# A change to a kernel

A Trainium2 kernel in raw Bass. Each change is traced through the code before it is run; then its result is given, and at the end why.

## The inputs

From the reference program:

~~~python
D_MODEL = 1024
BATCH = 1
SEQ = 512
DEPTH = 2
N_MIXERS = 2
HEAD_DIM = 64
A_Q_HEADS = 12
A_KV_HEADS = 4
A_GROUP = A_Q_HEADS // A_KV_HEADS
WINDOW = 128
BLOCK = 128
SPAN = BLOCK + 2 * WINDOW
B_HEADS = 12
GRID_W = 64
NB_ROWS_MAX = 8
NB_COLS = 16
MEM_HEADS = 4
MEM_LEN = 256
N_BUCKETS = 32
MAX_DISTANCE = 128
D_FF = -(-8 * D_MODEL // (3 * 256)) * 256
RMS_EPS = 1e-6
A_IN = (A_Q_HEADS + 2 * A_KV_HEADS + MEM_HEADS) * HEAD_DIM
B_IN = (3 * B_HEADS + MEM_HEADS) * HEAD_DIM
MIX_WIDTH = (A_Q_HEADS + MEM_HEADS) * HEAD_DIM
NEG = -1e30
DEPTH_2 = 1
DIL_GROUPS = ((128, 1), (512, 4), (2048, 16))
DIL_HEADS_PER_GROUP = 4
N_DIL_HEADS = DIL_HEADS_PER_GROUP * len(DIL_GROUPS)
N_SB_HEADS = 8
DIL_WIDTH = N_DIL_HEADS * HEAD_DIM
DIL_OUT_WIDTH = DIL_HEADS_PER_GROUP * HEAD_DIM
SB_WIDTH = N_SB_HEADS * HEAD_DIM
D_FF_2 = 4 * D_MODEL
NEG_INF = -1e30
IN_COLS = 3 * DIL_WIDTH + 3 * SB_WIDTH + 2 * D_MODEL
_drawn_inputs = setup_inputs
def setup_inputs(seed=0):
    out = dict(first_inputs(seed))
    for name, value in second_inputs(seed + 1).items():
        if name != "x":
            out[name + "_2"] = value
    return out
def setup_inputs(seed=0):
    import zlib
    import numpy as np
    out = dict(_drawn_inputs(seed))
    spreads = {}
    factors = {'sink_a': 8.0,
     'norm_mix_g_2': 8.0,
     'b_gate_2': 8.0,
     'norm_mlp_g_2': 5.097,
     'norm_final_g_2': 2.895}
    for name, (base, spread) in spreads.items():
        noise = np.random.default_rng([zlib.crc32(name.encode()), seed]).standard_normal(out[name].shape)
        drawn = base * np.exp(spread * noise) if base else spread * noise
        out[name] = __import__('jax').numpy.asarray(drawn.astype(out[name].dtype))
    for name, factor in factors.items():
        out[name] = (out[name] * factor).astype(out[name].dtype)
    return out
~~~

## The kernel

This version passes the check below. Parts that the changes do not touch are left out, as marked.

~~~python
import math
from contextlib import ExitStack
import numpy as np
import concourse.bass as bass
from concourse import mybir
P = 128
D = 1024
S = 512
DC = D // P
HD = 64
MEM = 256
FF = 2816
FC = FF // P
GRID = 64
# ... lines 15 to 18 left out
N_SB = 8
# ... lines 20 to 23 left out
    def __init__(self, loops, tiles, width=S):
        self.loops, self.tiles, self.width = loops, tiles, width
        self.units = [u for tile in tiles for u in tile]
        assert loops == 1 or (len(self.units) % 4 == 0 and len(tiles) % 4 == 0)
def program(nc, t, out):
    F32, F32R = mybir.dt.float32, mybir.dt.float32r
    ALU, ACT, AX = mybir.AluOpType, mybir.ActivationFunctionType, mybir.AxisListType
# ... lines 31 to 39 left out
    w_out = [square(t["w_out"][0]), square(t["w_out"][1])]
# ... lines 41 to 57 left out
    with ExitStack() as ctx:
        at = [(nc.sbuf_base + 31) // 32 * 32]
        def place(name, shape, dt=F32, offset=None):
            size = 4 * int(np.prod(shape[1:]))
            if offset is None:
                offset = at[0]
                at[0] += (size + 31) // 32 * 32
            return nc.alloc_sbuf_tensor_at(name, shape, dt, offset=offset)
        xT = place("xT", [P, DC, S])
        h_hi = place("h_hi", [P, DC, S], F32R)
        h_lo_at = at[0]
        h_lo = place("h_lo", [P, DC, S], F32R)
# ... lines 70 to 74 left out
        K = 1024
# ... lines 76 to 81 left out
        v_buf = place("v_buf", [P, 4, 768], F32, high)
        prob = place("prob", [P, 3, 1280], F32, high + 12 * K)
# ... lines 84 to 90 left out
        f_in_big = place("f_in_big", [P, DC, S], F32, low)
        y_buf = place("y_buf", [P, DC, S], F32, low)
        bias = place("bias", [P, 2, 1280])
# ... lines 94 to 99 stand in the diff
        col = place("col", [P, 4])
        col_mem = place("col_mem", [P, 2])
        mk = place("mk", [P, 2, 2, MEM])
        mv = place("mv", [P, 2, 2, 256])
        ident = place("ident", [P, P])
# ... lines 105 to 108 left out
        zero_bias = place("zero_bias", [P, MEM])
        grid_mask = place("grid_mask", [P, GRID])
        gains = place("gains", [P, N_GAINS])
# ... lines 112 to 120 stand in the diff
        toeplitz = place("toeplitz", [N_HEADS, S], F32, high + 17 * K)
        assert at[0] <= nc.sbuf_usable_end, at[0]
        ps = [ctx.enter_context(nc.psum_tensor(f"bank{i}", [P, 512], F32)) for i in range(8)]
        def sem(name):
            return ctx.enter_context(nc.semaphore(name))
        w_loaded = [sem(f"w_loaded{i}") for i in range(4)]
        w_hi_done, w_split, unit_done = sem("w_hi_done"), sem("w_split"), sem("unit_done")
        acc_read_act, merged = sem("acc_read_act"), sem("merged")
        consts_in, mem_in, table_in = sem("consts_in"), sem("mem_in"), sem("table_in")
        x_in = [sem("x_in0"), sem("x_in1")]
        consts_set = sem("consts_set")
        sq_done, sq_pooled, sq_summed = sem("sq_done"), sem("sq_pooled"), sem("sq_summed")
        ln_done, rstd_done, col_ready, col_read = sem("ln_done"), sem("rstd_done"), sem("col_ready"), sem("col_read")
        h_hi_done, h_ready = sem("h_hi_done"), sem("h_ready")
        x_ready, t_pool, t_dve = sem("x_ready"), sem("t_pool"), sem("t_dve")
        acc_read_dve = sem("acc_read_dve")
        act_done, prod_done, a_hi_done, a_ready = sem("act_done"), sem("prod_done"), sem("a_hi_done"), sem("a_ready")
        table_mm, table_set, table_out = sem("table_mm"), sem("table_set"), sem("table_out")
# ... lines 139 to 145 stand in the diff
        l_set, l_masked, c_ready, a_exp = sem("l_set"), sem("l_masked"), sem("c_ready"), sem("a_exp")
        y_ready, y_out = sem("y_ready"), sem("y_out")
        ON_PE = [True, True, False, True, False, True, False, True, False, True, False, False]
        summed_before = [sum(DC if pe else 1 for pe in ON_PE[:n]) for n in range(len(ON_PE) + 1)]
        pooled_before = [2 + (DC - 1) * sum(not pe for pe in ON_PE[:n]) for n in range(len(ON_PE) + 1)]
# ... lines 151 to 156 left out
        def job(head, qtile, q_chunk, half, pieces, vs, o, first, last, head_no):
            j = Job()
            j.head, j.qtile, j.q, j.half = head, qtile, q_chunk, half
            j.pieces, j.vs, j.o, j.first, j.last, j.head_no = pieces, vs, o, first, last, head_no
            j.width = sum(p["width"] for p in pieces)
            return j
        def rows(half):
            return slice(64 * half, 64 * half + 64)
        def mem_jobs(layer, head_no):
            jobs = []
            for m in range(4):
                half, c = m % 2, m // 2
# ... lines 169 to 175 stand in the diff
            return jobs
        def window_jobs():
            jobs = []
            for h in range(N_HEADS):
                half, c, kv, slot = h % 2, h // 2, h // 3, h % 2
                for i in range(4):
                    lo_t, hi_t = max(0, i - 1), min(3, i + 1)
                    keys = P * (hi_t - lo_t + 1)
                    if hi_t == i + 1:
                        b0, first_key, sink = 1 + P * (lo_t - i + 1), 0, keys
                    else:
                        b0, first_key, sink = 0, 1, 0
# ... lines 188 to 195 stand in the diff
            return jobs + mem_jobs(0, N_HEADS)
        def grid_jobs():
            jobs = []
            for h in range(N_HEADS):
                half, c, slot = h % 2, h // 2, h % 2
                for i in range(4):
# ... lines 202 to 208 stand in the diff
            return jobs + mem_jobs(1, N_HEADS)
        def dilated_jobs():
            jobs = []
            for s in range(4):
                half, slot = s % 2, s % 2
                for i in range(4):
                    pieces, vs, col = [], [], 0
                    for g in range(3):
                        c = (4 * g + s) // 2
                        lo_t = max(0, i - 1) if g == 0 else 0
                        keys = P * (i + 1 - lo_t)
                        b0 = P * (lo_t + 3 - i) + (-256 if g == 0 else 256 + 512 * (g - 1))
                        pieces.append(dict(k=k2_buf[rows(half), c, P * lo_t:P * lo_t + keys],
# ... lines 222 to 234 stand in the diff
        @block.sync
        def _(sp):
            for half in range(2):
                part = slice(4 * half, 4 * half + 4)
                sp.dma_start(xT[:, part, :], t["xT"][:, part, :]).then_inc(x_in[half], 16)
            unit = [0]
            def load(base, per_pass, q, j, src, size):
# ... lines 242 to 244 left out
                sp.dma_start(w_raw[:, u % 4, :size], src).then_inc(w_loaded[u % 4], 16)
            def dense(st):
                n = len(st.units)
                def body(q):
                    for j, (src, _, chunks) in enumerate(st.units):
                        load(unit[0], n, q, j, src(q).rearrange("p c j -> p (c j)"), chunks * P)
                if st.loops == 1:
                    body(0)
                else:
                    with sp.Fori(0, st.loops) as q:
                        body(q)
                unit[0] += n * st.loops
            def values(w, groups):
                for g in range(groups):
                    for half in range(2):
                        load(unit[0], 0, 0, 0, w[g][half].rearrange("p c j -> p (c j)"), DC * P)
                        unit[0] += 1
# ... lines 262 to 363 left out
        def _(act):
# ... lines 365 to 385 left out
            def dense(st, read=lambda q, k, done: None, more=True):
                n, base = len(st.units), unit[0]
                def body(q, skip=0):
                    j = 0
                    for k, tile in enumerate(st.tiles):
                        for _ in tile:
                            last = j == n - 1
                            if (more or not last) and j >= skip:
                                size = DC * P if last else st.units[j + 1][2] * P
                                w_hi_of(base, n, q, j + 1, size)
                            j += 1
                        read(q, k, base + n * q + j)
                first = 0
                if st.loops == 1 or ahead[0] > base + 1:
                    body(0, ahead[0] - base - 1)
                    first = 1
                if first < st.loops:
                    with act.Fori(first, st.loops) as q:
                        body(q)
                unit[0] += n * st.loops
                ahead[0] = unit[0] + 1
                side[0] += 1
            def values(groups, read):
                for g in range(groups):
                    for _ in range(2):
                        w_hi_of(unit[0], 0, 0, 1, DC * P)
                        unit[0] += 1
                    ahead[0] = unit[0] + 1
                    read(g, unit[0])
                    side[0] += 1
            def bank(k):
                return ps[4 * (side[0] % 2) + k % 4]
# ... lines 418 to 425 left out
            def squares(n, c, slot, src, width=S):
                square(n, c, src)
                nc.scalar.activation(sq[:, slot, :width], src, ACT.Square).then_inc(sq_done, 1)
            def lead(n, c, slot, src, dst, gain, width=S):
                nc.scalar.activation(dst, src, ACT.Copy, scale=gains[:, bass.ds(gain, 1)]).then_inc(h_hi_done, 1)
                squares(n, c, slot, src, width)
            def statistic(n, dst, width=S, b=0):
# ... lines 433 to 437 left out
                total = ps[4 * ((side[0] + 1) % 2) + b]
                nc.scalar.activation(dst[:, :width], total[:, :width], ACT.Ln, bias=eps[:, 0:1],
                                     scale=1.0 / D).then_inc(ln_done, 1)
                act.wait_ge(ln_done, n + 1)
                nc.scalar.activation(dst[:, :width], dst[:, :width], ACT.Exp, scale=-0.5).then_inc(rstd_done, 1)
            def read_f(n, f, gain):
                def read(q, k, done):
                    act.wait_ge(unit_done, done)
                    c = 4 * q + k
                    squares(n, c, k % 2, bank(k)[:, :])
                    nc.scalar.activation(chunk(f, c), bank(k)[:, :], ACT.Copy,
                                         scale=gains[:, bass.ds(c + gain, 1)]).then_inc(acc_read_act, 1)
                return read
            def columns(k_at, dst, n):
                def read(q, k, done):
                    if k == k_at:
                        cols[0] += 1
                        act.wait_ge(col_ready, cols[0])
                        nc.scalar.activation(dst[:, :n], ps[4 * ((side[0] + 1) % 2) + 2][:, :n], ACT.Copy).then_inc(col_read, 1)
                        if n == 4 and cols[0] == 1:
                            cols[0] += 1
                            act.wait_ge(col_ready, cols[0])
                            nc.scalar.activation(col_mem[:, :], ps[4 * ((side[0] + 1) % 2) + 3][:, :2],
                                                 ACT.Copy).then_inc(col_read, 1)
                return read
# ... lines 463 to 478 stand in the diff
                        if d >= 2:
                            act.wait_ge(pv_done, pv[0] + d - 1)
                        buf = pt_buf(d)
                        tile = 0
# ... lines 483 to 500 stand in the diff
            act.wait_ge(consts_in, 96)
            act.wait_ge(consts_set, 3)
            for c in range(DC):
                if c % 4 == 0:
                    act.wait_ge(x_in[c // 4], 16)
                lead(0, c, c % 2, xT[:, c, :], h_hi[:, c, :], G_MIX_PRE + c)
# ... lines 507 to 512 left out
            def mem_values(layer):
                def read(g, done):
                    act.wait_ge(unit_done, done)
                    for kt in range(2):
                        nc.scalar.activation(mv[:, layer, kt, :], bank(kt)[:, :256], ACT.Copy,
                                             scale=col_mem[:, kt:kt + 1]).then_inc(acc_read_act, 1)
                return read
            def read_values(g, done):
                act.wait_ge(unit_done, done)
# ... lines 522 to 535 stand in the diff
                if k % 2 == 0:
                    act.wait_ge(acc_read_dve, n_dve[0] + 4 * q + k + 1)
                    nc.scalar.activation(act_out[:, p, :], act_out[:, p, :], ACT.Silu).then_inc(act_done, 1)
                else:
                    act.wait_ge(prod_done, n_prod[0] + pair + 1)
                    nc.scalar.copy(chunk(a_hi, pair), raw[:, p, :]).then_inc(a_hi_done, 1)
            for layer in range(2):
                if layer:
                    for c in range(DC):
                        act.wait_ge(x_ready, n_x[0] - DC + c + 1)
                        lead(5, c, c % 2, xT[:, c, :], h_hi[:, c, :], G_MIX_PRE + 8 + c)
                    split_ahead()
                    statistic(5, rstd)
                dense((proj_a, proj_b)[layer], columns(4, col, 4))
                n_dve[0] += (6 + 8 + 2, 14)[layer]
                if layer == 0:
                    dense(mem_k[0])
                    values(1, mem_values(0))
                    n_dve[0] += 2
                    n_act[0] += 2
                    act.wait_ge(unit_done, unit[0])
# ... lines 557 to 564 stand in the diff
                    n_dve[0] += 2
                    n_act[0] += 2
                softmax_jobs(attention[layer], h_hi)
                for inner in range(2):
                    n = 2 + 4 * layer + 2 * inner
                    act.wait_ge(sq_summed, summed_before[n])
                    dense((w_out, down)[inner][layer], read_f(n, (f_in_big, f_in_h)[inner],
                                                              (G_MIX_POST, G_FFN_POST)[inner] + 8 * layer))
                    n_act[0] += DC
# ... lines 574 to 590 left out
            pt_buf = lambda d: (pt0_2, pt1)[d % 2]
# ... lines 592 to 663 left out
        def _(dve):
# ... lines 665 to 674 left out
            def dense(st, read=lambda q, k, done: None, more=True):
                n, base = len(st.units), unit[0]
                def body(q, skip=0):
                    j = 0
                    for k, tile in enumerate(st.tiles):
                        for _ in tile:
                            last = j == n - 1
                            if (more or not last) and j >= skip:
                                w_lo_of(base, n, q, j + 1, DC * P if last else st.units[j + 1][2] * P)
                            j += 1
                        read(q, k, base + n * q + j)
                first = 0
                if st.loops == 1 or ahead[0] > base + 1:
                    body(0, ahead[0] - base - 1)
                    first = 1
                if first < st.loops:
                    with dve.Fori(first, st.loops) as q:
                        body(q)
                unit[0] += n * st.loops
                ahead[0] = unit[0] + 1
                side[0] += 1
            def values(groups):
                for _ in range(2 * groups):
                    w_lo_of(unit[0], 0, 0, 1, DC * P)
                    unit[0] += 1
                ahead[0] = unit[0] + 1
                side[0] += groups
            def bank(k):
                return ps[4 * (side[0] % 2) + k % 4]
            def chunk(tensor, c):
                return tensor[:, bass.ds(c, 1), :].rearrange("p o s -> p (o s)")
            def trail(c, src, dst_hi, dst_lo, gain):
                dve.wait_ge(h_hi_done, n_h[0] + c + 1)
                nc.vector.scalar_tensor_tensor(dst_lo, src, gains[:, bass.ds(gain, 1)], dst_hi.bitcast(F32),
                                               ALU.mult, ALU.subtract).then_inc(h_ready, 1)
            def add_normed(n, f, gain):
                dve.wait_ge(rstd_done, n + 1)
                for c in range(DC + 1):
                    if c < DC:
# ... lines 714 to 716 left out
                        else:
                            nc.vector.tensor_tensor(f[:, c, :], f[:, c, :], rstd[:, :], ALU.mult).then_inc(t_dve, 1)
                            n_td[0] += 1
                            dve.wait_ge(t_dve, n_td[0])
                        nc.vector.tensor_tensor(xT[:, c, :], xT[:, c, :], f[:, c, :], ALU.add).then_inc(x_ready, 1)
                    if c:
                        trail(c - 1, xT[:, c - 1, :], h_hi[:, c - 1, :], h_lo[:, c - 1, :], gain + c - 1)
# ... lines 724 to 729 left out
            def read_qk(q_tiles, dst):
                def read(q, k, done):
                    dve.wait_ge(unit_done, done)
                    scale = HD ** -0.5 if k in q_tiles else 1.0
                    nc.vector.scalar_tensor_tensor(dst(k), bank(k)[:, :], scale, rstd[:, :], ALU.mult,
                                                   ALU.mult).then_inc(acc_read_dve, 1)
# ... lines 736 to 742 stand in the diff
                            dve.wait_ge(bias_in[j.slot], 16 * bias_loads(j))
                            if phase[0] < 2:
                                dve.wait_ge(bias_set, bias_sets(j))
                        if s >= 3:
                            dve.wait_ge(t_ready, turned(jobs, s - 3))
                        for k, p in enumerate(j.pieces):
                            dve.wait_ge(s_ready, masked[0] + 1)
                            if k:
                                dve.wait_ge(s_masked, masked[0])
# ... lines 752 to 789 stand in the diff
                return (6 * 0 + j.head // 2 + 1, 6 + 2 * (j.head // 2 + 1), 18 + j.head // 2 + 1)[phase[0]]
            def bias_sets(j):
                return (2 * (j.head + 1), 24 + j.head + 1)[phase[0]]
            dve.wait_ge(table_mm, 1)
            nc.vector.tensor_tensor(toeplitz[:, :], ps[0][:N_HEADS, :], window[:, :], ALU.add).then_inc(table_set, 1)
# ... lines 795 to 797 left out
            for c in range(DC):
                trail(c, xT[:, c, :], h_hi[:, c, :], h_lo[:, c, :], G_MIX_PRE + c)
# ... lines 800 to 805 left out
            def read_proj_a(q, k, done):
                if 6 <= k < 8:
                    dve.wait_ge(unit_done, done)
                    for kv in range(2):
                        for half in range(2):
                            nc.vector.tensor_tensor(k_buf[rows(half), 2 * (k - 6) + kv, :], bank(k)[rows(kv), :],
                                                    rstd[rows(kv), :], ALU.mult).then_inc(acc_read_dve, 1)
                else:
                    read_qk(range(10), lambda k: q_buf[:, k if k < 6 else k - 2, :])(q, k, done)
            def read_mem_k(layer):
                def read(q, k, done):
                    dve.wait_ge(unit_done, done)
                    nc.vector.tensor_tensor(mk[:, layer, k, :], bank(k)[:, :MEM], rstd_mem[:, :],
                                            ALU.mult).then_inc(acc_read_dve, 1)
# ... lines 820 to 947 left out
        def _(pe):
# ... lines 949 to 952 left out
            def bank(k):
                return ps[4 * (side[0] % 2) + k % 4]
# ... lines 955 to 970 left out
            def dense(st, rhs, reads, wait_rhs=None, first_sems=(), on_chunk=None, hooks=None):
                n, base = len(st.units), unit[0]
                begin_side()
                for s, v in first_sems:
                    pe.wait_ge(s, v)
                def body(q):
                    j = 0
                    for k, tile in enumerate(st.tiles):
                        if k >= 4:
                            s, b, per, i = reads[k - 4]
                            pe.wait_ge(s, b + per * q + i + 1)
                        elif not isinstance(q, int):
                            s, b, per, i = reads[(len(st.tiles) - 4 + k) % len(reads)]
                            pe.wait_ge(s, b + per * q - per + i + 1)
                        acc = bank(k)[:, :st.width]
                        steps = [(x, c) for x, (_, _, m) in enumerate(tile) for c in range(m)]
                        for at_, (x, c) in enumerate(steps):
                            if c == 0:
                                u = base + j
                                pe.wait_ge(w_split, base + n * q + j + 1)
                            chunk = tile[x][1] + c
                            if wait_rhs is not None and k == 0 and isinstance(q, int):
                                wait_rhs(chunk)
                            hi, lo = rhs(chunk)
                            cols = slice(P * c, P * c + P)
                            w1, w2 = w_hi[:, u % 2, cols], w_lo[:, u % 2, cols]
                            end = at_ == len(steps) - 1
                            mm(acc, w1, hi, start=at_ == 0, stop=False)
                            mm(acc, w1, lo, start=False, stop=False)
                            last = mm(acc, w2, hi, start=False, stop=end)
                            if c == tile[x][2] - 1:
                                last.then_inc(unit_done, 1)
                                j += 1
                            if on_chunk and k == 0 and isinstance(q, int):
                                on_chunk(chunk)
                        if hooks and isinstance(q, int) and k in hooks:
                            hooks[k]()
                first = 0
                if st.loops == 1 or on_chunk or hooks:
                    body(0)
                    first = 1
                if first < st.loops:
                    with pe.Fori(first, st.loops) as q:
                        body(q)
                unit[0] += n * st.loops
            def act_reads(k, per=None):
                return [(acc_read_act, n_act[0], per or k, i) for i in range(k)]
            def values(groups, hi, lo, tiles, reads_per_group):
                for g in range(groups):
                    begin_side()
                    for half in range(2):
                        u = unit[0]
                        pe.wait_ge(w_split, u + 1)
                        for c in range(4):
                            cols = slice(256 * c, 256 * c + 256)
                            w1, w2 = w_hi[:, u % 2, cols], w_lo[:, u % 2, cols]
                            for kt in range(tiles):
                                keys = slice(P * kt, P * kt + P)
                                a1, a2 = hi[:, 4 * half + c, keys], lo[:, 4 * half + c, keys]
                                acc = bank(kt)[:, :256]
                                mm(acc, a1, w1, start=half == 0 and c == 0, stop=False)
                                mm(acc, a1, w2, start=False, stop=False)
                                last = mm(acc, a2, w1, start=False, stop=half == 1 and c == 3)
                        last.then_inc(unit_done, 1)
                        unit[0] += 1
                    end_side(act=reads_per_group)
# ... lines 1037 to 1044 left out
            def add_pooled(n):
# ... lines 1046 to 1050 left out
                mm(stat_bank()[:, :], ones[:, :], sq[:, 1, :], start=False, stop=True).then_inc(sq_summed, 1)
                n_norm[0] += 1
            def turn_rms(n, src, tiles, b):
                def turn():
                    pe.wait_ge(rstd_done, n + 1)
                    for kt in range(tiles):
                        last = mm(stat_bank(b)[:, kt:kt + 1], src[:, P * kt:P * kt + P], ident[:, 0:1],
                                  start=True, stop=True)
                    last.then_inc(col_ready, 1)
                    n_col[0] += 1
                return turn
            def wait_h(c):
                pe.wait_ge(h_ready, n_h[0] - DC + c + 1)
# ... lines 1064 to 1076 stand in the diff
                            if p["sink"] is not None:
                                last = mm(acc[:, p["sink"]:p["sink"] + 1], q, zero_bias[rows(j.half), 0:1],
                                          start=True, stop=True)
                            last.then_inc(s_ready, 1)
                            scored[0] += 1
# ... lines 1082 to 1095 stand in the diff
                    d = s - S_LAG_V
                    if 0 <= d < n:
# ... lines 1098 to 1112 stand in the diff
            pe.wait_ge(consts_set, 3)
            pe.wait_ge(sq_pooled, 2)
            pe.wait_ge(table_set, 1)
            def h(c):
                return h_hi[:, c, :], h_lo[:, c, :]
# ... lines 1118 to 1129 left out
            for layer in range(2):
# ... lines 1131 to 1133 left out
                reads = [(acc_read_dve, n_dve[0], 0, sum(counts[:i + 1]) - 1) for i in range(len(counts))]
                dense((proj_a, proj_b)[layer], h, reads, wait_h, on_chunk=lambda c: add_square(n, c),
                      hooks={0: mem_stat, 3: turn_both} if layer == 0 else {3: turn_rms(n, rstd, 4, 2)})
                end_side(dve=sum(counts))
                if layer == 0:
                    n_h[0] += DC
# ... lines 1140 to 1146 stand in the diff
                    end_side(dve=2)
# ... lines 1148 to 1154 stand in the diff
                n_h[0] += DC
                dense(gate_up[layer], h, dve_reads(4), wait_h, on_chunk=lambda c: add_square(n + 1, c))
                n_a[0] += FC
                end_side(dve=2 * FC)
                dense(down[layer], a, act_reads(4), first_sems=[(a_ready, n_a[0])])
# ... lines 1160 to 1163 left out
            dense(proj_dil, h, dve_reads(12), wait_h, on_chunk=lambda c: add_square(9, c),
                  hooks={3: turn_rms(9, rstd, 4, 2)})
# ... lines 1166 to 1172 stand in the diff
            wait_reads((n_act[0], n_dve[0], n_x[0]))
            for s in range(N_SB + 2):
                if s < N_SB:
                    z = [ps[3 * (s % 2) + b] for b in range(3)]
                    c, r = s // 2, rows(s % 2)
                    if s >= 2:
                        pe.wait_ge(a_exp, 3 * (s - 1))
                    for b, kts in enumerate(((0,), (1, 3), (2,))):
                        for kt in kts:
                            _, col, _ = STICK[kt]
                            last = mm(z[b][:, col:col + S - P * kt], k2_buf[r, c, P * kt:P * kt + P],
                                      q_buf[r, c, P * kt:], start=kt != 3, stop=False, skip_group_check=True)
                        last.then_inc(z_ready, 1)
                e = s - 1
                if 0 <= e < N_SB:
# ... lines 1188 to 1190 left out
                    for b, kts in enumerate(((0,), (1, 3), (2,))):
                        for kt in kts:
                            _, col, at_ = STICK[kt]
                            mm(z[b][:, col:col + S - P * kt], neg_tri[:, :], L[:, at_:at_ + S - P * kt],
                                      start=False, stop=False, skip_group_check=True)
                            for later in range(kt + 1, 4):
                                w = S - P * later
                                first = col + P * (later - kt)
                                src = STICK[later][2]
                                mm(z[b][:, first:first + w], neg_ones[:, :], L[:, src:src + w],
                                          start=False, stop=False, skip_group_check=True)
                            last = mm(z[b][:, col:col + P], ident[:, :], unseen[:, :], start=False, stop=False,
                                      skip_group_check=True)
                        last.then_inc(c_ready, 1)
                e = s - 2
                if e >= 0:
# ... lines 1207 to 1220 stand in the diff
            begin_side()
            with pe.Fori(0, DC) as q:
                for k, tile in enumerate(gates.tiles):
# ... lines 1224 to 1227 left out
                    for c in range(chunks):
                        hi, lo = gates_rhs(k)(tile[0][1] + c)
                        w1, w2 = w_hi[:, u % 2, P * c:P * c + P], w_lo[:, u % 2, P * c:P * c + P]
                        mm(bank(k)[:, :], w1, hi, start=c == 0, stop=False)
                        mm(bank(k)[:, :], w1, lo, start=False, stop=False)
                        last = mm(bank(k)[:, :], w2, hi, start=False, stop=c == chunks - 1)
                    last.then_inc(unit_done, 1)
# ... lines 1235 to 1239 left out
            dense(w_out2, a, x_reads(), first_sems=[(a_ready, n_a[0])])
            end_side(x=DC)
            n_h[0] += DC
            for hf in range(2):
# ... lines 1244 to 1249 left out
                for st in mlp_out[hf]:
                    dense(st, a, x_reads(), first_sems=[(a_ready, n_a[0])])
# ... lines 1252 to 1263 left out
def _constants():
    rel = np.arange(512) - 255
    window = np.where(np.abs(rel) <= 128, 0.0, NEG).astype(np.float32)
    col = np.arange(GRID)
# ... lines 1268 to 1273 left out
    for head in range(12):
# ... lines 1275 to 1327 left out
        "w_out": np.stack([_tiles(x["w_out"][i]) for i in range(2)]),
# ... lines 1329 to 1341 left out
def kernel(**inputs):
# ... lines 1343 to 1348 left out
    t["table_scratch"] = nc.dram_tensor("table_scratch", [12, P, 512], f32, kind="Internal").ap()
# ... lines 1350 to 1354 left out
~~~

## The check

Each version is built for the chip and then run in the instruction-level simulator with its race detector on. The run must end, and the outputs must be finite and agree with the reference within bounds. A version can fail by a data race, a semaphore race, a deadlock, NaN or inf, wrong values, a read of memory that it has not written, or a refusal by the build. The simulator fills memory that was never written with NaN and refuses most reads of bytes that still belong to an earlier tile.

## Change 1, to the kernel above

~~~diff
--- before.py
+++ after.py
@@ -94,6 +94,7 @@
         sq = place("sq", [P, 2, S])
         raw = place("raw", [P, 2, S])
         act_out = place("act_out", [P, 2, S])
+        o_tok = act_out[:, 0, :].rearrange("p (t c) -> p t c", t=4)
         sq_sum = place("sq_sum", [P, S])
         rstd = place("rstd", [P, S])
         rstd_mem = place("rstd_mem", [P, MEM])
@@ -112,9 +113,9 @@
         sinks = place("sinks", [P, N_HEADS])
         eps = place("eps", [P, 1])
         low_stat = place("low_stat", [P, 4, 4])
-        sums = place("sums", [P, 4, 4])
-        den = place("den", [P, 4])
-        rden = place("rden", [P, 4])
+        sums = place("sums", [P, 2, 4, 3])
+        den = place("den", [P, 2, 4])
+        rden = place("rden", [P, 2, 4])
         one_hot = place("one_hot", [32, S], F32, high + 12 * K)
         table = place("table", [32, N_HEADS], F32, high + 14 * K)
         window = place("window", [N_HEADS, S], F32, high + 15 * K)
@@ -139,7 +140,7 @@
         bias_in = [sem("bias_in0"), sem("bias_in1")]
         bias_set = sem("bias_set")
         s_ready, s_masked, p_exp = sem("s_ready"), sem("s_masked"), sem("p_exp")
-        den_done, rden_done, p_ready = sem("den_done"), sem("rden_done"), sem("p_ready")
+        den_done, rden_done, o_scaled, o_turned = sem("den_done"), sem("rden_done"), sem("o_scaled"), sem("o_turned")
         t_ready, pt_copied, pv_done = sem("t_ready"), sem("pt_copied"), sem("pv_done")
         o_hi_done, o_ready = sem("o_hi_done"), sem("o_ready")
         z_ready, z_abs, e_done, l_done = sem("z_ready"), sem("z_abs"), sem("e_done"), sem("l_done")
@@ -169,7 +170,7 @@
                 for i in range(4):
                     piece = dict(k=mk[rows(half), layer, c, :], bias=zero_bias[:, :], width=MEM,
                                  keys=MEM, first_key=0, sink=None, at=0)
-                    vs = [mv[:, layer, kt, P * c:P * c + P] for kt in range(2)]
+                    vs = [mv[:, layer, kt, HD * m:HD * m + HD] for kt in range(2)]
                     jobs.append(job(N_HEADS + m, i, q_buf[rows(half), 6 + c, P * i:P * i + P], half,
                                     [piece], vs, (6 + c, half), i == 0, i == 3, head_no + m))
                     jobs[-1].slot = None
@@ -188,8 +189,7 @@
                     piece = dict(k=k_buf[rows(half), kv, P * lo_t:P * lo_t + keys],
                                  bias=bias[:, slot, b0:b0 + keys + 1], width=keys + 1, keys=keys,
                                  first_key=first_key, sink=sink, at=0)
-                    vs = [v_buf[:, kt, :512].rearrange("p (k c) -> p k c", k=4)[:, kv, :]
-                          for kt in range(lo_t, hi_t + 1)]
+                    vs = [v_buf[:, kt, HD * kv:HD * kv + HD] for kt in range(lo_t, hi_t + 1)]
                     jobs.append(job(h, i, q_buf[rows(half), c, P * i:P * i + P], half, [piece], vs,
                                     (c, half), i == 0, i == 3, h))
                     jobs[-1].slot = slot
@@ -202,7 +202,7 @@
                     b0 = (6 - 2 * i) * GRID
                     piece = dict(k=k_buf[rows(half), c, :], bias=bias[:, slot, b0:b0 + S], width=S,
                                  keys=S, first_key=0, sink=None, at=0)
-                    vs = [v_buf[:, kt, P * c:P * c + P] for kt in range(4)]
+                    vs = [v_buf[:, kt, HD * h:HD * h + HD] for kt in range(4)]
                     jobs.append(job(h, i, q_buf[rows(half), c, P * i:P * i + P], half, [piece], vs,
                                     (c, half), i == 0, i == 3, h))
                     jobs[-1].slot = slot
@@ -222,13 +222,14 @@
                                            q=q_buf[rows(half), c, P * i:P * i + P],
                                            bias=bias[:, slot, b0:b0 + keys], width=keys, keys=keys,
                                            first_key=0, sink=None, at=col))
-                        vs += [v_buf[:, kt, P * c:P * c + P] for kt in range(lo_t, i + 1)]
+                        v = HD * (4 * g + s)
+                        vs += [v_buf[:, kt, v:v + HD] for kt in range(lo_t, i + 1)]
                         col += keys
                     jobs.append(job(s, i, None, half, pieces, vs, (s // 2, half), i == 0, i == 3, s))
                     jobs[-1].slot = slot
             return jobs
         attention = [window_jobs(), grid_jobs(), dilated_jobs()]
-        S_LAG_T, S_LAG_V = 2, 3
+        S_LAG_T, S_LAG_V, S_LAG_O = 2, 3, 4
         STICK = {0: (0, 0, 0), 1: (1, 0, 512), 3: (1, 384, 896), 2: (2, 0, 1024)}
         STICK_BANKS = [(0, 512), (512, 512), (1024, 256)]
         block = ctx.enter_context(nc.Block())
@@ -463,16 +464,19 @@
             cols = [0]
             def softmax_jobs(jobs, o_hi):
                 n = len(jobs)
-                for s in range(n + S_LAG_V):
+                for s in range(n + S_LAG_O):
                     if s < n:
                         j = jobs[s]
                         masked[0] += len(j.pieces)
                         act.wait_ge(s_masked, masked[0])
+                        head = heads[0] + j.head_no
+                        if j.first and head >= 2:
+                            act.wait_ge(rden_done, head - 1)
                         top = low_stat[:, s % 4, len(j.pieces) - 1:len(j.pieces)]
                         for k, p in enumerate(j.pieces):
                             part = prob[:, s % 3, p["at"]:p["at"] + p["width"]]
                             nc.scalar.activation(part, part, ACT.Exp, bias=top, scale=-1.0,
-                                                 accum_out=sums[:, s % 4, k:k + 1]).then_inc(p_exp, 1)
+                                                 accum_out=sums[:, head % 2, j.qtile, k:k + 1]).then_inc(p_exp, 1)
                     d = s - S_LAG_T
                     if 0 <= d < n:
                         j = jobs[d]
@@ -483,18 +487,18 @@
                         for p in j.pieces:
                             w = p["keys"]
                             act.wait_ge(t_ready, pieces[0] + 1)
-                            nc.scalar.activation(buf[:, tile:tile + w], ps[4 + pieces[0] % 2][:, :w],
+                            nc.scalar.activation(buf[:, tile:tile + w], ps[3 + pieces[0] % 2][:, :w],
                                                  ACT.Copy).then_inc(pt_copied, 1)
                             tile += w
                             pieces[0] += 1
-                    d = s - S_LAG_V
-                    if 0 <= d < n and jobs[d].last:
-                        j = jobs[d]
-                        act.wait_ge(pv_done, pv[0] + d + 1)
-                        r = rows(j.half)
-                        nc.scalar.copy(o_hi[r, j.o[0], :], ps[6 + j.head_no % 2][r, :]).then_inc(o_hi_done, 1)
+                    d = s - S_LAG_O
+                    if d >= 0 and jobs[d].last and jobs[d].half:
+                        pairs[0] += 1
+                        act.wait_ge(o_turned, pairs[0])
+                        nc.scalar.copy(o_hi[:, jobs[d].o[0], :], ps[7][:, :]).then_inc(o_hi_done, 1)
                 pv[0] += n
-            masked, pieces, pv = [0], [0], [0]
+                heads[0] += jobs[-1].head_no + 1
+            masked, pieces, pv, heads, pairs = [0], [0], [0], [0], [0]
             pt_buf = lambda d: (pt0, pt1)[d % 2]
             w_hi_of(0, 0, 0, 0, DC * P)
             ahead[0] = 1
@@ -522,14 +526,6 @@
                 for kt in range(4):
                     nc.scalar.activation(v_buf[:, kt, 256 * g:256 * g + 256], bank(kt)[:, :256], ACT.Copy,
                                          scale=col[:, kt:kt + 1]).then_inc(acc_read_act, 1)
-            def read_values_twice(g, done):
-                act.wait_ge(unit_done, done)
-                for kt in range(4):
-                    src = bank(kt)[:, :256].rearrange("p (k c) -> p k c", c=HD)
-                    dst = v_buf[:, kt, :512].rearrange("p (k h c) -> p k h c", h=2, c=HD)
-                    for half in range(2):
-                        nc.scalar.activation(dst[:, :, half, :], src, ACT.Copy,
-                                             scale=col[:, kt:kt + 1]).then_inc(acc_read_act, 1)
             def read_gate(q, k, done):
                 p = k // 2
                 pair = 2 * q + p
@@ -557,8 +553,8 @@
                     for c in range(DC):
                         nc.scalar.activation(mh_hi[:, c, :], memT[:, c, :], ACT.Copy,
                                              scale=gains[:, G_MEM + 8 + c:G_MEM + 9 + c]).then_inc(h_hi_done, 1)
-                values((1, 3)[layer], (read_values_twice, read_values)[layer])
-                n_act[0] += (8, 12)[layer]
+                values((1, 3)[layer], read_values)
+                n_act[0] += (4, 12)[layer]
                 if layer == 0:
                     dense(mem_k[1])
                     values(1, mem_values(1))
@@ -736,7 +732,7 @@
                 return read
             def softmax_jobs(jobs, o_hi, o_lo):
                 n = len(jobs)
-                for s in range(n + S_LAG_V):
+                for s in range(n + S_LAG_O):
                     if s < n:
                         j = jobs[s]
                         if j.slot is not None and j.first:
@@ -752,38 +748,45 @@
                             start = low_stat[:, s % 4, k - 1:k] if k else BIG
                             nc.vector.tensor_tensor_reduce(
                                 out=prob[:, s % 3, p["at"]:p["at"] + p["width"]],
-                                in0=ps[masked[0] % 4][:, :p["width"]], in1=p["bias"], scale=-1.0,
+                                in0=ps[masked[0] % 3][:, :p["width"]], in1=p["bias"], scale=-1.0,
                                 scalar=start, op0=ALU.add, op1=ALU.min,
                                 accum_out=low_stat[:, s % 4, k:k + 1]).then_inc(s_masked, 1)
                             masked[0] += 1
-                    d = s - 1
-                    if 0 <= d < n:
-                        j = jobs[d]
-                        expd[0] += len(j.pieces)
-                        dve.wait_ge(p_exp, expd[0])
-                        i, m = d % 4, len(j.pieces)
-                        total = sums[:, i, 0:1]
-                        if m > 1:
-                            nc.vector.tensor_reduce(den[:, i:i + 1], sums[:, i, :m], axis=AX.X, op=ALU.add).then_inc(den_done, 1)
-                            dens[0] += 1
-                            dve.wait_ge(den_done, dens[0])
-                            total = den[:, i:i + 1]
-                        nc.vector.reciprocal(rden[:, i:i + 1], total).then_inc(rden_done, 1)
-                        rdens[0] += 1
-                        dve.wait_ge(rden_done, rdens[0])
-                        part = prob[:, d % 3, :j.width]
-                        nc.vector.tensor_scalar(part, part, rden[:, i:i + 1], None, ALU.mult).then_inc(p_ready, 1)
                     d = s - S_LAG_V
                     if 0 <= d < n and jobs[d].last:
                         j = jobs[d]
+                        i, m = heads[0] % 2, len(j.pieces)
+                        dve.wait_ge(p_exp, exps[0] + sum(len(x.pieces) for x in jobs[:d + 1]))
+                        total = sums[:, i, :, 0]
+                        if m > 1:
+                            nc.vector.tensor_reduce(den[:, i, :], sums[:, i, :, :m], axis=AX.X,
+                                                    op=ALU.add).then_inc(den_done, 1)
+                            dens[0] += 1
+                            dve.wait_ge(den_done, dens[0])
+                            total = den[:, i, :]
+                        nc.vector.reciprocal(rden[:, i, :], total).then_inc(rden_done, 1)
+                        heads[0] += 1
+                        dve.wait_ge(rden_done, heads[0])
+                        dve.wait_ge(pv_done, pv[0] + d + 1)
+                        if heads[0] > 2:
+                            dve.wait_ge(o_turned, (heads[0] - 1) // 2)
+                        mine = slice(HD * j.half, HD * j.half + HD)
+                        acc = ps[5 + i][:, :4 * HD].rearrange("p (t c) -> p t c", t=4)
+                        nc.vector.tensor_tensor(o_tok[:, :, mine], acc,
+                                                rden[:, i, :].rearrange("p (t o) -> p t o", o=1)
+                                                .to_broadcast([P, 4, HD]), ALU.mult).then_inc(o_scaled, 1)
+                    d = s - S_LAG_O
+                    if d >= 0 and jobs[d].last and jobs[d].half:
+                        c = jobs[d].o[0]
                         o_count[0] += 1
                         dve.wait_ge(o_hi_done, o_count[0])
-                        r = rows(j.half)
-                        nc.vector.tensor_tensor(o_lo[r, j.o[0], :], ps[6 + j.head_no % 2][r, :],
-                                                o_hi[r, j.o[0], :].bitcast(F32), ALU.subtract).then_inc(o_ready, 1)
+                        nc.vector.tensor_tensor(o_lo[:, c, :], ps[7][:, :], o_hi[:, c, :].bitcast(F32),
+                                                ALU.subtract).then_inc(o_ready, 1)
+                pv[0] += n
+                exps[0] += sum(len(j.pieces) for j in jobs)
                 pieces0[0] += sum(len(j.pieces) for j in jobs)
                 phase[0] += 1
-            masked, expd, dens, rdens, o_count, pieces0, phase = [0], [0], [0], [0], [0], [0], [0]
+            masked, exps, dens, heads, pv, o_count, pieces0, phase = [0], [0], [0], [0], [0], [0], [0], [0]
             def turned(jobs, s):
                 return pieces0[0] + sum(len(j.pieces) for j in jobs[:s + 1])
             def bias_loads(j):
@@ -1064,13 +1067,13 @@
             def softmax_jobs(jobs, pt_buf):
                 wait_reads((n_act[0], n_dve[0], n_x[0]))
                 n = len(jobs)
-                for s in range(n + S_LAG_V):
+                for s in range(n + S_LAG_O):
                     if s < n:
                         j = jobs[s]
                         for p in j.pieces:
-                            if scored[0] >= 4:
-                                pe.wait_ge(s_masked, scored[0] - 3)
-                            acc = ps[scored[0] % 4]
+                            if scored[0] >= 3:
+                                pe.wait_ge(s_masked, scored[0] - 2)
+                            acc = ps[scored[0] % 3]
                             f, w = p["first_key"], p["keys"]
                             q = p.get("q", j.q)
                             last = mm(acc[:, f:f + w], q, p["k"], start=True, stop=True)
@@ -1082,14 +1085,14 @@
                     d = s - S_LAG_T
                     if 0 <= d < n:
                         j = jobs[d]
-                        ready[0] += 1
-                        pe.wait_ge(p_ready, ready[0])
+                        ready[0] += len(j.pieces)
+                        pe.wait_ge(p_exp, ready[0])
                         for p in j.pieces:
                             if turned[0] >= 2:
                                 pe.wait_ge(pt_copied, turned[0] - 1)
                             at_ = p["at"] + p["first_key"]
                             for kt in range(p["keys"] // P):
-                                last = nc.tensor.transpose(ps[4 + turned[0] % 2][:, P * kt:P * kt + P],
+                                last = nc.tensor.transpose(ps[3 + turned[0] % 2][:, P * kt:P * kt + P],
                                                            prob[:, d % 3, at_ + P * kt:at_ + P * kt + P], ident[:, :])
                             last.then_inc(t_ready, 1)
                             turned[0] += 1
@@ -1098,15 +1101,25 @@
                         j = jobs[d]
                         copied[0] += len(j.pieces)
                         pe.wait_ge(pt_copied, copied[0])
-                        if j.first:
-                            if j.head_no >= 2:
-                                pe.wait_ge(o_ready, heads[0] + j.head_no - 1)
-                        acc = ps[6 + j.head_no % 2][:, P * j.qtile:P * j.qtile + P]
+                        head = heads[0] + j.head_no
+                        if j.first and head >= 2:
+                            pe.wait_ge(o_scaled, head - 1)
+                        acc = ps[5 + head % 2][:, HD * j.qtile:HD * j.qtile + HD]
                         for x, v in enumerate(j.vs):
-                            last = mm(acc, v, pt_buf(d)[:, P * x:P * x + P], start=x == 0, stop=x == len(j.vs) - 1)
+                            last = mm(acc, pt_buf(d)[:, P * x:P * x + P], v, start=x == 0,
+                                      stop=x == len(j.vs) - 1)
                         last.then_inc(pv_done, 1)
+                    d = s - S_LAG_O
+                    if d >= 0 and jobs[d].last and jobs[d].half:
+                        pe.wait_ge(o_scaled, heads[0] + jobs[d].head_no + 1)
+                        if outs[0]:
+                            pe.wait_ge(o_ready, outs[0])
+                        for i in range(4):
+                            last = nc.tensor.transpose(ps[7][:, P * i:P * i + P], o_tok[:, i, :], ident[:, :])
+                        last.then_inc(o_turned, 1)
+                        outs[0] += 1
                 heads[0] += jobs[-1].head_no + 1
-            scored, ready, turned, copied, heads = [0], [0], [0], [0], [0]
+            scored, ready, turned, copied, heads, outs = [0], [0], [0], [0], [0], [0]
             pe.wait_ge(table_in, 48)
             mm(ps[0][:N_HEADS, :], table[:, :], one_hot[:, :], start=True, stop=True).then_inc(table_mm, 1)
             pe.wait_ge(consts_in, 96)
@@ -1140,7 +1153,7 @@
                     dense(mem_k[0], mh, dve_reads(2), wait_h)
                     end_side(dve=2)
                     values(1, mh_hi, mh_lo, 2, 2)
-                values((1, 3)[layer], h_hi, h_lo, 4, (8, 4)[layer])
+                values((1, 3)[layer], h_hi, h_lo, 4, 4)
                 if layer == 0:
                     n_h[0] += DC
                     dense(mem_k[1], mh, dve_reads(2), wait_h)
@@ -1148,7 +1161,7 @@
                     values(1, mh_hi, mh_lo, 2, 2)
                 softmax_jobs(attention[layer], lambda d: (pt0, pt1)[d % 2])
                 n = 2 + 4 * layer
-                dense(w_out[layer], h, act_reads(4), first_sems=[(o_ready, heads[0])])
+                dense(w_out[layer], h, act_reads(4), first_sems=[(o_ready, outs[0])])
                 end_side(act=DC)
                 add_pooled(n)
                 n_x[0] += DC
@@ -1166,7 +1179,7 @@
             end_side(dve=12)
             values(3, h_hi, h_lo, 4, 4)
             softmax_jobs(attention[2], lambda d: (pt0_2, pt1)[d % 2])
-            pe.wait_ge(o_ready, heads[0])
+            pe.wait_ge(o_ready, outs[0])
             dense(proj_sb, h, dve_reads(8))
             end_side(dve=8)
             values(2, h_hi, h_lo, 4, 4)
@@ -1207,14 +1220,14 @@
                     A = (prob[:, 2, :], pt1[:, :])[e % 2]
                     pe.wait_ge(a_exp, 3 * (e + 1))
                     if e >= 2:
-                        pe.wait_ge(o_ready, heads[0] + e - 1)
+                        pe.wait_ge(o_ready, outs[0] + e - 1)
                     for kt in range(4):
                         src = STICK[kt][2]
                         last = mm(ps[6 + e % 2][:, P * kt:], v_buf[:, kt, P * (e // 2):P * (e // 2) + P],
                                   A[:, src:src + S - P * kt], start=kt == 0, stop=kt == 3, skip_group_check=True)
                     last.then_inc(pv_done, 1)
-            heads[0] += N_SB
-            pe.wait_ge(o_ready, heads[0])
+            outs[0] += N_SB
+            pe.wait_ge(o_ready, outs[0])
             def gates_rhs(q_tile):
                 return h if q_tile < 2 else (lambda c: (o2_hi[:, c, :], o2_lo[:, c, :]))
             base = unit[0]
~~~

### Trace

1. The hunks, in order.
- `o_tok`: a view of `act_out[:, 0, :]`, shape [P, 4, 128].
- `sums` becomes [P,2,4,3]; `den` and `rden` become [P,2,4].
- `p_ready` goes; `o_scaled` and `o_turned` come.
- `vs` become 64-column slices of `mv` and `v_buf` in the four job builders; `S_LAG_O = 4`.
- ACT softmax: wait on `rden_done`; sums by `head % 2`; pt banks 3,4; `o_hi` copied from `ps[7]` per pair.
- `read_values_twice` removed; `n_act` (4, 12).
- DVE softmax: score banks %3; reciprocal once per head; scales `ps[5+i]` into `o_tok`; `o_lo` from `ps[7]`.
- PE softmax: banks %3, 3+%2, 5+%2; waits on `p_exp`; PV operands swapped; transposes of `o_tok` into `ps[7]`.
- PE `values` reads 4; `o_ready` waits use `outs`, also in the stick-breaking part.

2. Job counts. Window: 48 + 16 = 64 jobs, 16 heads, 8 pairs. Grid: the same. Dilated: 16 jobs, 4 heads, 2 pairs, 3 pieces each. `heads[0]` runs 16, 32, 36 on ACT and PE; DVE adds 1 per head and reaches the same values. These are even, so DVE's `i = heads[0] % 2` equals `head % 2` and equals `j.half`.

3. Score banks. `pe.wait_ge(s_masked, scored[0] - 2)`: at scored = 3 the wait is for 1, DVE's read of piece 0 in `ps[0]`. DVE reads `ps[masked[0] % 3]` after `s_ready`. Indices match.

4. Is `prob` safe without `p_ready`? PE now waits `p_exp >= ready[0]`, counted in pieces. ACT increments once per piece, so the counts agree (dilated job 0: 128 + 3). DVE's overwrite of slot `s % 3` still waits `t_ready >= turned(jobs, s - 3)`. Transposes go to `ps[3 + turned % 2]` after `pt_copied >= turned - 1`, and ACT reads the same bank after `t_ready`. Closed by those waits.

5. `sums`. ACT writes `sums[:, head%2, qtile, k]`. For head 2, first job: `rden_done >= 1`, the reciprocal of head 0, which read slot 0 (directly, or after `den_done`). DVE reads head 0's sums after `p_exp >= 4`. All four qtile entries are written, with `m` columns each; m = 3 fits the last dimension. `rden[:, i]` is rewritten two heads later by DVE. Its earlier reader is DVE's own `tensor_tensor`, with self-waits on later DVE instructions in between (`rden_done` of head h+1 completes after it in the FIFO queue). `rden_done` previously counted jobs; lines 820–947 are left out, and no printed line uses it elsewhere.

6. PV. `mm(acc, pt[:, P*x:P*x+P], v)`: lhsT is [keys, 128 queries] and rhs is [keys, 64], so the output is [128, 64] at columns `64*qtile` of `ps[5 + head%2]`. Each qtile starts a new group in the same bank with `start=True`. The Trainium skill, "PSUM — Partial Sum Buffer", states that this clears the bits and not the data. The earlier groups are already finished, so their data stays. DVE reads columns 0..255 after `pv_done >= pv + d + 1`, and all were written. Reuse: head 2 first waits `o_scaled >= 1`, DVE's read for head 0. Head 1 writes bank 6 while DVE reads bank 5. No collision.

7. Value columns. Window: `HD*kv`, kv 0..3, columns 0..255, written by `read_values` with g = 0. Grid: `HD*h` up to 768. Dilated: `64*(4g+s)` up to 704+64. Mem: `HD*m` within 256. The previous slices took 128-column chunk c and rows `half`, which is column 64·(2c+half), the same head. Counts: ACT gives 4 increments for layer 0, `n_act += 4`, and PE `end_side(act=4)`. They agree.

8. `o_tok`. DVE writes half columns after `o_turned >= (heads-1)//2` with heads already incremented. Head 2: heads = 3, wait 1, the transposes of pair 0. Head 3: heads = 4, wait 1. Head 4: wait 2. PE reads after `o_scaled >= head + 1` (2 for pair 0), when both halves are written. The transpose of `o_tok[:, i, :]` [tokens, 128 channels] gives channels on partitions, with the even head at rows 0–63, as before.

9. Does `o_tok` collide with other users of `act_out`? In layer 0 attention, no printed line uses it earlier. For layer 1: ACT's Silu on `act_out` precedes `prod_done`, then `a_ready`, which PE's down projection waits on; attention comes later through the PE chain to `s_ready`. After attention, gate writes to `act_out` follow PE's `unit_done`, issued after the transposes; PE also waited `o_ready`, which follows `o_turned`. For the dilated phase, use of `act_out` in lines 592–663 and 820–947 is left out. What follows the phase waits behind `pe.wait_ge(o_ready, outs[0])`.

10. `ps[7]`. PE writes after `o_ready >= outs`, DVE's read of the previous pair. ACT reads after `o_turned`. DVE reads after `o_hi_done`, so the three are serialised. For the first pair, `wait_reads` covers the dense reads. Could the later dense work hit banks 0–7 early? `w_out` waits `o_ready >= 8`, then 16; `proj_sb` waits 18. The last `o_ready` follows all attention work. In the stick-breaking part, `outs + e - 1` starts from 18 and ends at 26. DVE's `o_count` counts pairs as ACT increments them. The ACT and DVE stick-breaking lines are left out. If they use `o_count` and `pv`, these follow. A new DVE name `pv` could clash only with unseen code.

11. Deadlock around head 1 (last job d = 7).
- PE step 10: PV(7). Step 11: scores 11, transpose 9 (needs exp 9), PV(8), which is head 2 first and needs `o_scaled >= 1`, given at DVE step 6. Then it waits `o_scaled >= 2`.
- DVE step 10: mask 10 needs `t_ready(7)` (PE step 9). Then it needs `p_exp` 8 and `pv_done` 8 (PE step 10), and gives `o_scaled` = 2.
- DVE step 11: mask 11, then it waits `o_hi_done`.
- ACT step 11: exp 11 needs mask 11; copy pt(9) follows PE step 11's transpose; then `o_turned` 1 comes at the end of PE step 11, which needs nothing later from ACT than pt copy 8 (ACT step 10).
- ACT step 8 needs `rden_done` 1 (DVE step 6). ACT step 12 needs 2 (step 10).
- DVE step 14 needs `o_turned` 1 (step 11).
No cycle.

12. Dilated, three pieces over three banks. PE scores of job s need the masks of job s−1, made at DVE step s−1; those need PE's scores of step s−1 and DVE step s−2's tail (`pv_done` from PE step s−2, `o_hi_done` from ACT step s−2). The third transpose of job d waits for ACT's copy of its first piece, at ACT step s after exp(s); mask(s) needs the scores already issued and `t_ready(s-3)`. All satisfied earlier. At the last step, s = n+3 gives d = n−1, in range.

13. Was any order lost on `o_hi = h_hi`? ACT writes after `o_turned`, from PE transposes that come after all projections reading h. Previously the link was `pv_done`; it is equivalent.

14. Legality. The DVE multiply has one PSUM input, and an SBUF broadcast second input starting at partition 0. The transpose is fp32 in and out. SBUF growth is a few bytes per partition. The dtype of `pt0`/`pt1` and `mm` are left out; swapping the operands keeps the same pair of tensors.

15. Values. Unnormalised exp values lie in [0,1] and are scaled after PV. The sink column stays in the sum and is not transposed. The result is mathematically the same.

16. Weighing. No certain fault appears in the printed lines. The riskiest new access is the shared `o_tok` write against PE's transposes, closed by `dve.wait_ge(o_turned, (heads[0] - 1) // 2)` and `pe.wait_ge(o_scaled, ...)`. The remaining risk lies in unseen stick-breaking counters and uses of `act_out`. The forecast is a pass.

Verdict before the run: it passes the check (chance of passing: 77 in 100).

### Result

The version passed the check.

## Why change 1 passed

A near version failed with a data race:

~~~text
PsumBankConflict: PSUM bank conflict (core 0): PE WRITE(bank6) and the earlier DVE READ(bank6) both use PSUM bank 6, partitions 0-31, and nothing orders them: the earlier instruction is DVE instruction #82 and engine PE is only synchronized with DVE instructions through #80.
Prior Instruction I-4193 : DVE TensorTensor wait:S[pv_done]>=4 out=[dt.float32@act_out_72_set:[[1024, 128], [128, 4], [1, 64]]] in=[dt.float32@bank6_set:[[512, 128], [128, 4], [1, 64]], dt.float32@rden_93_set:[[8, 128], [1, 4], [0, 64]]] op=AluOpType.mult  update:S[o_scaled]++1
[cut]
~~~

From that version to this one:

~~~diff
--- before.py
+++ after.py
@@ -488,5 +488,5 @@
                             w = p["keys"]
                             act.wait_ge(t_ready, pieces[0] + 1)
-                            nc.scalar.activation(buf[:, tile:tile + w], ps[4 + pieces[0] % 2][:, :w],
+                            nc.scalar.activation(buf[:, tile:tile + w], ps[3 + pieces[0] % 2][:, :w],
                                                  ACT.Copy).then_inc(pt_copied, 1)
                             tile += w
@@ -749,5 +749,5 @@
                             nc.vector.tensor_tensor_reduce(
                                 out=prob[:, s % 3, p["at"]:p["at"] + p["width"]],
-                                in0=ps[masked[0] % 4][:, :p["width"]], in1=p["bias"], scale=-1.0,
+                                in0=ps[masked[0] % 3][:, :p["width"]], in1=p["bias"], scale=-1.0,
                                 scalar=start, op0=ALU.add, op1=ALU.min,
                                 accum_out=low_stat[:, s % 4, k:k + 1]).then_inc(s_masked, 1)
@@ -772,6 +772,6 @@
                             dve.wait_ge(o_turned, (heads[0] - 1) // 2)
                         mine = slice(HD * j.half, HD * j.half + HD)
-                        acc = ps[6][:, :].rearrange("p (t c) -> p t c", t=4)
-                        nc.vector.tensor_tensor(o_tok[:, :, mine], acc[:, :, mine],
+                        acc = ps[5 + i][:, :4 * HD].rearrange("p (t c) -> p t c", t=4)
+                        nc.vector.tensor_tensor(o_tok[:, :, mine], acc,
                                                 rden[:, i, :].rearrange("p (t o) -> p t o", o=1)
                                                 .to_broadcast([P, 4, HD]), ALU.mult).then_inc(o_scaled, 1)
@@ -1072,7 +1072,7 @@
                         j = jobs[s]
                         for p in j.pieces:
-                            if scored[0] >= 4:
-                                pe.wait_ge(s_masked, scored[0] - 3)
-                            acc = ps[scored[0] % 4]
+                            if scored[0] >= 3:
+                                pe.wait_ge(s_masked, scored[0] - 2)
+                            acc = ps[scored[0] % 3]
                             f, w = p["first_key"], p["keys"]
                             q = p.get("q", j.q)
@@ -1093,5 +1093,5 @@
                             at_ = p["at"] + p["first_key"]
                             for kt in range(p["keys"] // P):
-                                last = nc.tensor.transpose(ps[4 + turned[0] % 2][:, P * kt:P * kt + P],
+                                last = nc.tensor.transpose(ps[3 + turned[0] % 2][:, P * kt:P * kt + P],
                                                            prob[:, d % 3, at_ + P * kt:at_ + P * kt + P], ident[:, :])
                             last.then_inc(t_ready, 1)
@@ -1105,7 +1105,7 @@
                         if j.first and head >= 2:
                             pe.wait_ge(o_scaled, head - 1)
-                        col = P * j.qtile + HD * j.half
+                        acc = ps[5 + head % 2][:, HD * j.qtile:HD * j.qtile + HD]
                         for x, v in enumerate(j.vs):
-                            last = mm(ps[6][:, col:col + HD], pt_buf(d)[:, P * x:P * x + P], v, start=x == 0,
+                            last = mm(acc, pt_buf(d)[:, P * x:P * x + P], v, start=x == 0,
                                       stop=x == len(j.vs) - 1)
                         last.then_inc(pv_done, 1)
~~~

The tightest place is the PV accumulator. PE writes head h+1 while DVE may still be scaling head h, because `pe.wait_ge(o_scaled, head - 1)` orders PE only behind the read of two heads back. That is enough only because `acc = ps[5 + head % 2]` on PE and `ps[5 + i]` on DVE give neighbouring heads different banks. The extra bank comes from cutting the score ring to `% 3` and moving the transposes to banks 3 and 4.

The near version put both heads of a pair into `ps[6]`, at `col = P * j.qtile + HD * j.half`. The message names the DVE read I-4193 with `wait:S[pv_done]>=4`, the scaling of head 0 into `act_out`. The line of the PE write is cut from the message, but the waits leave only the PV matmuls of job 4, the first job of head 1: `head >= 2` is false there, so no `o_scaled` wait is issued. Its wait on `pt_copied` reaches, through ACT's wait on `s_masked`, only the mask of job 6, which stands two DVE instructions before the scaling; this fits #80 against #82. The columns were disjoint. The Trainium skill, "PSUM — Partial Sum Buffer", states that two engines on one bank and quadrant at once collide even at different columns, with an error status and mostly wrong reads. The message applies the same rule. Neither version is shown on a chip (not run).

The trace in hindsight. The forecast was right. Step 6 decided it: "Head 1 writes bank 6 while DVE reads bank 5", with head 2 held by `o_scaled >= 1`. That is the place where the near version broke, although step 16 ranked `o_tok` as the riskiest access. Two details are false on recount, and neither touches the verdict. Step 7 says that the previous slices took chunk `c`; the window jobs took chunk `kv`, which `read_values_twice` filled with the same head in both halves. Step 10 lets `outs + e - 1` run from 18 to 26; for e = 2 to 7 it runs from 19 to 24, and 26 is the wait after `outs[0] += N_SB`. Steps 5, 9, 10 and 14 rested on left-out lines: other uses of `rden_done` and `act_out`, the stick-breaking counters, and the dtypes of `pt0`, `pt1` and `mm`. The pass settles those doubts for the build and the simulator only.

To carry over. When a change reassigns PSUM banks in a pipelined raw Bass loop, check for each PE write which other engine's read of the same bank may still be open, whatever the columns. A wait that reaches only two heads back needs two alternating banks, where neighbouring heads use the same quadrants and nothing else orders them.
